# A change to a kernel

A Trainium2 kernel in raw Bass. Each change is traced through the code before it is run; then its result is given, and at the end why.

## The inputs

From the reference program:

~~~python
D_MODEL = 1024
BATCH = 1
SEQ = 256
DEPTH = 1
CHUNK = 64
N_META = 16
Q_BLOCK = 128
SB_HEADS = 8
SB_HEAD_DIM = 64
SB_WIDTH = SB_HEADS * SB_HEAD_DIM
MLA_HEADS = 8
MLA_Q_LORA = 384
MLA_KV_LORA = 256
MLA_NOPE = 64
MLA_ROPE = 32
MLA_V = 64
MLA_WIDTH = MLA_HEADS * MLA_V
ROPE_THETA = 10000.0
N_BRANCH = 2
IN_COLS = 3 * SB_WIDTH + MLA_Q_LORA + MLA_KV_LORA + MLA_ROPE + N_BRANCH * D_MODEL
D_FF = 2816
EPS = 1e-6
NEG_INF = -1e30
PAD_CHUNK_ID = 2 ** 30
N_HEADS = 8
HEAD_DIM = 64
ATTN_WIDTH = N_HEADS * HEAD_DIM
CONV_WIDTH = D_MODEL // 2
CONV_KERNEL = 31
N_EXPERTS = 32
TOP_K = 4
D_EXPERT = D_MODEL
SWIGLU_LIMIT = 7.0
SWIGLU_ALPHA = 1.702
MOE_BLOCK = 128
RMS_EPS = 1e-5
LN_EPS = 1e-5
N_MOD = 6
COL_SIZES = (CONV_WIDTH, CONV_WIDTH,
             ATTN_WIDTH, ATTN_WIDTH, ATTN_WIDTH,
             N_HEADS,
             D_MODEL, D_MODEL)
IN_COLS_2 = sum(COL_SIZES)
_drawn_inputs = setup_inputs
def setup_inputs(seed=0):
    out = dict(first_inputs(seed))
    for name, value in second_inputs(seed + 1).items():
        if name != "x":
            out[name + "_2"] = value
    return out
def setup_inputs(seed=0):
    import zlib
    import numpy as np
    out = dict(_drawn_inputs(seed))
    spreads = {}
    factors = {'ffn1_pre_g': 3.162,
     'ffn1_post_g': 4.167,
     'mix_pre_g': 2.759,
     'b_gate': 7.509,
     'q_norm_g': 8.0,
     'kv_norm_g': 8.0,
     'mix_post_g': 3.677,
     'ffn2_pre_g': 5.335,
     'ffn2_post_g': 7.506,
     'b_ada_2': 3.853,
     'norm1_g_2': 8.0,
     'conv_b_2': 55.12,
     'conv_ln_g_2': 38.978,
     'conv_ln_b_2': 64.0,
     'norm2_g_2': 3.195,
     'b_router_2': 29.313,
     'b_exp_in_2': 23.69,
     'b_exp_out_2': 64.0}
    for name, (base, spread) in spreads.items():
        noise = np.random.default_rng([zlib.crc32(name.encode()), seed]).standard_normal(out[name].shape)
        drawn = base * np.exp(spread * noise) if base else spread * noise
        out[name] = __import__('jax').numpy.asarray(drawn.astype(out[name].dtype))
    for name, factor in factors.items():
        out[name] = (out[name] * factor).astype(out[name].dtype)
    return out
~~~

## The kernel

This version passes the check below. Parts that the changes do not touch are left out, as marked.

~~~python
import concourse.bass as bass
from concourse import mybir
from concourse.alu_op_type import AluOpType as ALU
from contextlib import ExitStack
import numpy as np
P = 128
D = 1024
KD = D // P
SEQ = 256
META = 16
TOK = SEQ + META
FF = 2816
NF = FF // P
# ... lines 14 to 25 left out
PIECE = 2048
BLK = 16
RING = 6
SLOTS = 12
STAGED = 6
PLACE = (3, 4, 5, 2, 1, 0)
SPLIT_BUFS = 3
SLOT_TOK = 64
MIDDLE = E / 2 - 0.5
MAX_BLOCKS = E + SEQ * TOPK // SLOT_TOK
# ... lines 36 to 51 left out
SPLIT_PIECES = (list(range(0, MIX1_AT + MIX1_PROJ)) + list(MIX1_GATES) + list(MIX1_OUT)
                + list(range(FFN2_AT, DENSE)))
ORDER = {p: n for n, p in enumerate(SPLIT_PIECES)}
BUF = {}
# ... lines 56 to 59 left out
    BUF[_p] = (_p - MIX1_GATES[0] + 1) % 2
# ... lines 61 to 67 left out
REST_COLS = 512
RESTS = PIECE // REST_COLS
POOL_PIECES = [p for p in SPLIT_PIECES if p >= MIX2_AT]
# ... lines 71 to 76 left out
    at = 0
# ... lines 78 to 88 left out
    at = 0
# ... lines 90 to 100 left out
        at, n = CONST[name]
# ... lines 102 to 130 left out
def build(nc, xT_in, stream, ada, c_in, cols_in, const_in, w_exp_in, w_exp_out, b_exp, out):
# ... lines 132 to 138 left out
    with ctx:
        def sb(name, shape, dt=f32):
            return ctx.enter_context(nc.sbuf_tensor(name, shape, dt))
        def sem(name):
            return ctx.enter_context(nc.semaphore(name))
        place = [-(-nc.sbuf_base // 64) * 64]
        def at_place(name, shape, dt=f32, over=None):
# ... lines 146 to 150 left out
        res, _ = at_place("res", [P, KD, TOK])
        ring, ring_at = at_place("ring", [P, SLOTS, PIECE])
        nrm, nrm_at = at_place("nrm", [P, KD, TOK])
        sq, sq_at = at_place("sq", [P, KD, TOK])
        ARENA = 16896
        arena, arena_at = at_place("arena", [P, ARENA])
# ... lines 157 to 160 left out
        w_hi, _ = at_place("w_hi", [P, SPLIT_BUFS, PIECE], f32r, over=ring_at + RING * slot_bytes)
        w_lo, _ = at_place("w_lo", [P, SPLIT_BUFS, PIECE], f32r, over=ring_at + (RING + SPLIT_BUFS) * slot_bytes)
# ... lines 163 to 169 left out
        small = sb("small", [P, 512])
        rstd = sb("rstd", [P, TOK])
        rtmp = sb("rtmp", [P, TOK])
# ... lines 173 to 175 left out
        bank = [ctx.enter_context(nc.psum_tensor(f"bank{i}", [P, 512], f32)) for i in range(8)]
        def const(name, lo=0, hi=None, rows=P):
            at, n = CONST[name]
            return cst[0:rows, at + lo:at + (n if hi is None else hi)]
        def vec(name, i=0, n=1, rows=P):
            at, _ = COLS[name]
            return col[0:rows, at + i:at + i + n]
        class Area:
            def __init__(self, whole, at=0):
                self.whole, self.at = whole, at
            def take(self, *shape):
# ... lines 187 to 189 left out
                assert self.at <= self.whole.shape[1], (self.at, self.whole.shape)
                if len(shape) == 2:
                    v = v.rearrange("p (a b) -> p a b", a=shape[0])
                if len(shape) == 3:
# ... lines 194 to 199 stand in the diff
        g1s = sm_area.take(8)
        g2s = sm_area.take(8)
# ... lines 202 to 220 left out
        x_all = arena[:, 0:KD * TOK].rearrange("p (a b) -> p a b", a=KD)
        a.take(2, NF, TOK)
        sig = a.take(2, TOK)
        hid = a.take(TOK)
        ada_w = a.take(2, D)
        c_all = a.take(D)
        ada_t = a.take(D)
        BIAS_AT = ARENA - 3 * D // 2
# ... lines 229 to 234 stand in the diff
        sb_k = a.take(4, TOK)
        sb_v = a.take(3, 512)
        x_mix1 = arena[:, a.at:a.at + KD * TOK].rearrange("p (a b) -> p a b", a=KD)
        lat_sq = arena[:, a.at:a.at + 5 * TOK].rearrange("p (a b) -> p a b", a=5)
# ... lines 239 to 257 left out
        mix_o = graw[:, 0:8, :]
        x_out1 = graw[:, 0:8, :]
        sq_mix = graw[:, 8:16, :]
# ... lines 261 to 273 left out
        x_mix2 = arena[:, a.at:a.at + KD * SEQ].rearrange("p (a b) -> p a b", a=KD)
# ... lines 275 to 296 left out
        S = a.take(2, SLOT_TOK)
# ... lines 298 to 328 left out
        x_in = sem("x_in")
        const_sem = sem("const_in")
        const_rest = sem("const_rest")
        cols_sem = sem("cols_in")
# ... lines 333 to 341 left out
        stored_out = sem("stored_out")
        act_chain = sem("act_chain")
# ... lines 344 to 349 stand in the diff
        x_high = sem("x_high")
        x_split = sem("x_split")
# ... lines 352 to 357 left out
        def bases(*parts):
            at, found = 0, {}
            for name, n in parts:
                found[name] = at
# ... lines 362 to 371 stand in the diff
            proj: bases(("lat", 7), ("qk", 8), ("v", 1), ("uq", 8), ("ukv", 5), ("gates", 16), ("o1", 8),
# ... lines 373 to 381 stand in the diff
        fin_x = sem("fin_x")
        hid_ready = sem("hid_ready")
# ... lines 384 to 386 left out
        w_split = sem("w_split_pool")
        w_lower = sem("w_lower_dve")
        down_ready = sem("down_ready")
# ... lines 390 to 395 stand in the diff
        sp_done = sem("sp_done")
# ... lines 397 to 399 left out
        av_done = sem("av_done")
# ... lines 401 to 410 stand in the diff
        conv_out = sem("conv_out")
# ... lines 412 to 455 left out
        def real(x):
            return x[:, META:TOK]
        block = ctx.enter_context(nc.Block())
        @block.sync
        def _(sp):
# ... lines 461 to 496 left out
            def stage_piece(e, j):
                to, src = stage[:, PLACE[j % STAGED], :], expert_piece(e, j)[1]
                if j >= 8:
                    to = to.rearrange("p (t n) -> p t n", t=2)
                sp.dma_start(to, src).then_inc(slot_in[j], 16)
            for j in (0, 1, 2, 3, 8, 11, 4, 5, 6, 9, 7, 10):
# ... lines 503 to 508 left out
                dst, src = expert_piece(0, j)
# ... lines 510 to 542 left out
        def _(pe):
            mm = nc.tensor.matmul
            pe.wait_ge(const_sem, 16)
            def norm_sum(n, tiles, width, squares=sq):
                for m in range(tiles):
                    pe.wait_ge(n_sq, AT[n_sq][n] + m + 1)
                    last = mm(bank[7][:, 0:width], const("ones"), squares[:, m, 0:width],
                              start=(m == 0), stop=(m == tiles - 1))
                last.then_inc(n_sum, 1)
            def norm_sum_of_two(n, width, squares=sq):
                pe.wait_ge(n_side, AT[n_side][n] + 1)
                mm(bank[7][:, 0:width], const("ones"), squares[:, KD - 2, 0:width], start=True, stop=False)
# ... lines 555 to 560 stand in the diff
            def three(out_, wh, wl, xh, xl, start, stop):
                begin = mm(out_, wh, xh, start=start, stop=False)
                mm(out_, wh, xl, start=False, stop=False)
                return begin, mm(out_, wl, xh, start=False, stop=stop)
            def ffn(f, at, lo):
                w = TOK - lo
                base = f * NF
                def first_tiles():
# ... lines 569 to 571 left out
                    for k in range(KD):
                        pe.wait_ge(x_split, AT[x_split]["f2_pre"] + k + 1)
# ... lines 574 to 657 left out
            def natural(cur, n_k, parts, ready):
# ... lines 659 to 670 left out
                last.then_inc(ready, 1)
# ... lines 672 to 689 left out
                pe.wait_ge(x_split, AT[x_split][n] + k + 1)
                return split_x(k, lo, hi)
# ... lines 692 to 701 stand in the diff
            for i in range(4, 7):
                pe.wait_ge(evac["lat"], (i - 3) if i < 6 else 5)
# ... lines 704 to 714 left out
            for m in range(2):
                pe.wait_ge(n_sq, AT[n_sq]["ckv"] + m + 1)
                last = mm(bank[0][:, 0:TOK], const("ones"), lat_sq[:, 3 + m, :], start=(m == 0), stop=(m == 1))
            last.then_inc(n_sum, 1)
            pe.wait_ge(n_out, AT[n_out]["cq"] + 3)
# ... lines 720 to 724 left out
            pe.wait_ge(n_out, AT[n_out]["ckv"] + 2)
# ... lines 726 to 777 left out
            def pv(h, v, ready, parts):
# ... lines 779 to 870 left out
            out_proj("o1", lambda k: (y_hi[:, k, :], y_lo[:, k, :]), lambda k: (yy_hi[:, k, :], yy_lo[:, k, :]),
                     lambda: pe.wait_ge(y_part["sb"], 4), lambda: pe.wait_ge(y_part["mla"], 4))
            for m in range(KD):
                if m >= 2:
# ... lines 875 to 889 stand in the diff
            for m in range(2, CT):
                pe.wait_ge(evac["conv"], m - 1)
# ... lines 892 to 1061 left out
            width = MAX_BLOCKS + 1
# ... lines 1063 to 1129 left out
        def _(act):
            A = nc.scalar.activation
            act.dma_start(cst[:, 0:NFIRST], const_in[:, 0:NFIRST]).then_inc(const_sem, 16)
            seen = [0]
            def link(ins):
                seen[0] += 1
                ins.then_inc(act_chain, 1)
                act.wait_ge(act_chain, seen[0])
            tables = [None]
            def use(which):
                if tables[0] != which:
                    tables[0] = which
                    if isinstance(which, str):
                        act.preload_act_table_set(which)
                    else:
                        act.preload_act_table(which)
            def squares(n, tiles, src, after=None, first=0):
                for m in range(tiles):
                    if after is not None:
# ... lines 1149 to 1160 stand in the diff
                if last_user(p) is not None:
                    act.wait_ge(freed, n * RING + (RING - 1 + last_user(p) + 2))
                A(w_hi[:, BUF[p], :], ring[:, p % RING, :], ACT.Copy).then_inc(w_high, 1)
            def split_input(n, x, width, lo=0):
                for m in range(KD):
                    act.wait_ge(n_out, AT[n_out][n] + m + 1)
                    A(x_hi[:, m, lo:lo + width], x[:, m, 0:width], ACT.Copy).then_inc(x_high, 1)
                    if m == THIRD and n != "f1_pre":
                        split_piece((MIX1_AT if n == "mix_pre" else FFN2_AT) + 2)
            def shifted(n, shift, to, x, done):
                for m in range(KD):
                    act.wait_ge(n_out, AT[n_out][n] + m + 1)
                    A(to(m), x[:, m, 0:SEQ], ACT.Identity, bias=mod[:, shift + m:shift + m + 1]).then_inc(done, 1)
                    if m == THIRD and n == "n1":
                        split_piece(MIX2_AT + 2)
            def ffn(f, at, w):
                base = f * NF
                def step(j, ready, it=None, split=True):
                    if split:
                        split_piece(at + j + 2, it)
                    act.wait_ge(up_ready, ready)
                    A(sig[:, j % 2, 0:w], bank[(j % 2) * 2][:, 0:w], ACT.Silu).then_inc(exp_ready, 1)
                whole = NF // RING
                if f:
                    for j in range(RING):
                        step(j, base + j + 1, split=(j > 0))
                with act.Fori(f, whole) as it:
                    for j in range(RING):
# ... lines 1189 to 1202 stand in the diff
            use("natural_log_exp_and_others")
            split_piece(FFN1_AT)
            act.wait_ge(const_sem, 16)
            root("f1_pre", TOK, D, "eps1")
            split_input("f1_pre", x_all, TOK)
            split_piece(FFN1_AT + 1)
            use(ACT.Silu)
# ... lines 1210 to 1218 stand in the diff
                if i % 2 == 0 and at + i // 2 + 2 <= last and (at, i) != (MIX1_AT, 0):
                    split_piece(at + i // 2 + 2)
            for i in range(7):
                two_ahead(i, MIX1_AT, MIX1_AT + MIX1_PROJ - 1)
                act.wait_ge(proj, AT[proj]["lat"] + i + 1)
                A(lat[:, i, :], bank[i if i < 4 else i % 2][:, 0:TOK], ACT.Copy).then_inc(evac["lat"], 1)
            act.wait_ge(evac["lat"], 5)
            for i in range(8):
                two_ahead(7 + i, MIX1_AT, MIX1_AT + MIX1_PROJ - 1)
                act.wait_ge(proj, AT[proj]["qk"] + i + 1)
                if i < 4:
                    A(sb_q[:, i, :], bank[2 + i % 2][:, 0:SEQ], ACT.Copy, scale=0.125).then_inc(evac["qk"], 1)
                else:
                    A(sb_k[:, i - 4, :], bank[2 + i % 2][:, 0:TOK], ACT.Copy).then_inc(evac["qk"], 1)
                if i == 2:
                    for m in range(5):
                        lo = META if m < 3 else 0
                        A(lat_sq[:, m, 0:TOK - lo], lat[:, m, lo:TOK], ACT.Square).then_inc(n_sq, 1)
            split_piece(MIX1_GATES[0])
            root("cq", SEQ, 384, "eps1")
            act.wait_ge(n_out, AT[n_out]["cq"] + 3)
# ... lines 1240 to 1253 left out
            def gate_evac(i, which):
                act.wait_ge(proj, AT[proj][which] + i + 1)
                if which == "gates":
                    A(graw[:, i, :], bank[6 + i % 2][:, 0:SEQ], ACT.Identity,
                      bias=vec("b_gate", i)).then_inc(evac[which], 1)
# ... lines 1259 to 1316 left out
            for h in range(HEADS):
# ... lines 1318 to 1321 left out
                act.wait_ge(soft["mla"]["pt"], h + 1)
                if h >= 2:
                    act.wait_ge(soft["mla"]["pv"], h - 1)
                A(pt_sb[0:META, h % 2, 384:640], bank[3][0:META, 0:256], ACT.Copy)\
                    .then_inc(soft["mla"]["pt_a"], 1)
                y_evac(h - 1, yy_hi, soft["mla"]["pv"], soft["mla"]["y"])
            y_evac(HEADS - 1, yy_hi, soft["mla"]["pv"], soft["mla"]["y"])
# ... lines 1329 to 1334 stand in the diff
                act.wait_ge(evac["o1"], m + 1)
                A(x_hi[:, m, 0:SEQ], x_out1[:, m, :], ACT.Copy).then_inc(x_high, 1)
            for m in range(KD):
                if m % 2 == 0:
                    split_piece(MIX1_OUT[5] + m // 2 if m < 4 else FFN2_AT + (m - 4) // 2)
                if m == 3:
# ... lines 1341 to 1360 stand in the diff
                A(x_mix2[:, m, 0:SEQ], x_mix2[:, m, 0:SEQ], ACT.Identity, bias=mod[:, m:m + 1])\
                    .then_inc(x_whole, 1)
            use(ACT.Sigmoid)
# ... lines 1364 to 1375 left out
            A(lft[0:8, :], lft[0:8, :], ACT.Ln, bias=const("one", rows=8)).then_inc(evac["f"], 1)
            for i in range(8):
                two_ahead(i, MIX2_AT + CT, DENSE)
                if i == 4:
                    act.wait_ge(logf_t, 1)
                    A(lfn[:, :, :].rearrange("p a b -> p (a b)"), bank[2][:, 0:16], ACT.Copy).then_inc(logf_n, 1)
# ... lines 1382 to 1459 left out
            A(xg, bank[7][:, :], ACT.Copy).then_inc(m_xg, 1)
            act.wait_ge(m_xt, 1)
            A(xT[:, :, :, :].rearrange("p a b c -> p (a b c)"), bank[1][:, :], ACT.Copy).then_inc(m_xts, 1)
# ... lines 1463 to 1465 left out
            with act.Fori(0, n_blocks) as g:
                act.wait_ge(m_gl, g + 1)
                A(eg, gl, ACT.Sigmoid, scale=1.702).then_inc(m_eg, 1)
                act.wait_ge(m_gath, g + 2)
                act.wait_ge(m_xt, g + 1)
                A(xg, bank[0][:, :], ACT.Copy).then_inc(m_xg, 1)
                act.wait_ge(m_hmt, g + 1)
                A(hmT[:, :, :, :].rearrange("p a b c -> p (a b c)"), bank[4][:, :], ACT.Copy).then_inc(m_hms, 1)
                act.wait_ge(m_xt, g + 2)
                act.wait_ge(m_comb, g * 2 + 2)
                A(ST[:, :, :].rearrange("p a b -> p (a b)"), bank[0][:, 0:256], ACT.Copy).then_inc(m_sts, 1)
                act.wait_ge(m_y, g + 1)
                A(ye, bank[5][:, :], ACT.Copy).then_inc(m_ys, 1)
            use("natural_log_exp_and_others")
            for n, m in enumerate(FIN_ORDER):
                act.wait_ge(fin_x, n + 1)
                A(sq[:, n, 0:SEQ], fin[:, m, :], ACT.Square).then_inc(n_sq, 1)
            root("final", SEQ, D, "eps2")
# ... lines 1484 to 1495 stand in the diff
            pool.wait_ge(order_ready, 1)
# ... lines 1497 to 1500 left out
            with pool.Fori(1, E) as e:
                before = nc.snap(cum, engines=[ENG.Pool])
                for j in range(SLOTS):
                    pool.wait_ge(slot_in[j], e * 16 + (loaded[j] + 16))
                    pool.wait_ge(freed, before * SLOTS + (DENSE + RING + 1 - SLOTS + j))
                    pool.sem_inc(may_move, 1)
                    nc.gpsimd.tensor_copy(ring[:, j, :], stage[:, PLACE[j % STAGED], :]).then_inc(in_place, 1)
# ... lines 1508 to 1510 left out
        def _(dve):
            V = nc.vector
            seen = [0]
            def link(ins, *waits):
                seen[0] += 1
                ins.then_inc(dve_chain, 1)
                dve.wait_ge(dve_chain, seen[0])
            def mark(ins):
                seen[0] += 1
                ins.then_inc(dve_chain, 1)
            def settle():
                dve.wait_ge(dve_chain, seen[0])
            def stt(out_, in0, scalar, in1, op0, op1):
                return V.scalar_tensor_tensor(out=out_, in0=in0, scalar=scalar, in1=in1, op0=op0, op1=op1)
# ... lines 1525 to 1528 left out
            tt = V.tensor_tensor
            dve.sem_inc(freed, RING - 1)
            dve.sem_inc(hid_ready, 2)
            dve.sem_inc(down_out, 2)
            for s in (hid_split, m_acc):
                dve.sem_inc(s, 1)
            def rest(p):
                dve.wait_ge(w_high, ORDER[p] + 1)
                tt(w_lo[:, BUF[p], :], ring[:, p % RING, :], w_hi[:, BUF[p], :].bitcast(f32), ALU.subtract)\
                    .then_inc(w_lower, 1)
            dve.wait_ge(cols_sem, 16)
            mark(ts(half_f1, vec("f1_post", 0, 8), 0.5, None, ALU.mult))
            mark(ts(half_f2, vec("f2_post", 0, 8), 0.5, None, ALU.mult))
            def normed(n, tiles, src, gain, dst, then=lambda m: None):
                dve.wait_ge(n_rs, AT[n_rs][n] + 1)
                for m in range(tiles):
                    s = src(m)
                    stt(dst(m), s, gain(m), rstd[:, 0:s.shape[1]], ALU.mult, ALU.mult).then_inc(n_out, 1)
# ... lines 1547 to 1564 stand in the diff
                    tt(x_lo[:, m, lo:lo + width], x[:, m, 0:width], x_hi[:, m, lo:lo + width].bitcast(f32),
                       ALU.subtract).then_inc(x_split, 1)
                return of
            def add_squares(n, m, width, squares=sq):
                if not 1 <= m < KD - 1:
                    return
                dve.wait_ge(n_sq, AT[n_sq][n] + m + 1)
                if m > 1:
                    dve.wait_ge(dve_chain, added[n])
                s = squares[:, m, 0:width]
                last = tt(s, s, squares[:, m - 1, 0:width], ALU.add)
                if m == KD - 2:
                    last.then_inc(n_side, 1)
# ... lines 1578 to 1588 stand in the diff
                if n:
                    dve.wait_ge(ada_used, n)
                V.tensor_tensor_reduce(out=ada_t, in0=ada_w[:, n % 2, :], in1=c_all, scale=1.0, scalar=0.0,
                                       op0=ALU.mult, op1=ALU.add,
                                       accum_out=mod[:, n:n + 1]).then_inc(ada_used, 1)
            def ffn(f, at, w):
                base = f * NF
                def hidden(j):
# ... lines 1597 to 1599 left out
                    tt(hid[:, 0:w], sig[:, i, 0:w], bank[2 * i + 1][:, 0:w], ALU.mult).then_inc(hid_ready, 1)
# ... lines 1601 to 1604 left out
                    tt(lo, hid[:, 0:w], hi.bitcast(f32), ALU.subtract).then_inc(hid_split, 1)
# ... lines 1606 to 1613 left out
                m = 0
                for i in range(NF // 2):
# ... lines 1616 to 1622 stand in the diff
                    elif 3 <= i < 9:
                        split_bias(i - 3)
            def split_bias(n):
# ... lines 1626 to 1629 left out
                if n == 1:
                    link(tt(b_raw[three, :], b_raw[three, :], bias[three, :], ALU.subtract))
                if n in (2, 3):
                    rows = mid if n == 2 else low
                    link(V.tensor_copy(bias[rows, :], b_raw[rows, :]))
                if n == 4:
                    link(tt(b_raw[low, :], b_raw[low, :], bias[low, :], ALU.subtract))
# ... lines 1637 to 1647 stand in the diff
            normed("cq", 3, lambda m: lat[:, m, META:TOK], lambda m: vec("q_g", m), lambda m: lat[:, m, META:TOK])
            normed("ckv", 2, lambda m: lat[:, 3 + m, :], lambda m: vec("kv_g", m), lambda m: lat[:, 3 + m, :])
            rest(MIX1_GATES[1])
            dve.wait_ge(const_rest, 16)
            mark(tt(lat[:, 5, :], lat[:, 5, :], const("cos"), ALU.mult))
            mark(tt(lat[:, 6, :], lat[:, 6, :], const("sin"), ALU.mult))
            settle()
            tt(lat[:, 5, :], lat[:, 5, :], lat[:, 6, :], ALU.add).then_inc(roped, 1)
# ... lines 1656 to 1660 left out
            tt(uq[:, 4:6, :], uq[:, 4:6, :], uq[:, 6:8, :], ALU.add).then_inc(roped, 1)
# ... lines 1662 to 1719 left out
                V.tensor_copy(pt_sb[:, h % 2, 0:384], bank[2][:, 0:384]).then_inc(soft["mla"]["pt_v"], 1)
# ... lines 1721 to 1726 left out
            def gated(n, gr, tmp, to, then=lambda m: None):
                for m in range(KD):
# ... lines 1729 to 1736 left out
                    tt(to[:, m, 0:SEQ], tmp[:, 0, :], tmp[:, 1, :], ALU.add).then_inc(evac[n], 1)
# ... lines 1738 to 1741 left out
            def behind_o1(m):
                lower_x1(m)
                if m in (1, 3, 5):
                    rest(MIX1_OUT[2 + m // 2])
            gated("o1", graw, mtmp, x_out1, behind_o1)
            for p, tiles in ((MIX1_OUT[5], (1,)), (MIX1_OUT[6], (2,)), (MIX1_OUT[7], (3,)), (FFN2_AT, (4, 5)),
# ... lines 1748 to 1770 stand in the diff
            def shifted_lower(m):
# ... lines 1772 to 1779 stand in the diff
                    .then_inc(evac["conv"], 1)
            dve.wait_ge(evac["f"], 1)
            stt(lf[0:8, :], lf[0:8, :], 0.0, lft[0:8, :], ALU.min, ALU.subtract).then_inc(logf_ready, 1)
# ... lines 1783 to 1785 left out
            def conv_taps(n):
                for _ in range(n):
# ... lines 1788 to 1796 left out
                    else:
                        dve.wait_ge(dve_chain, tap_end[m])
                        if k < CONV_K - 1:
                            mark(stt(conv_acc[m], x, w, conv_acc[m], ALU.mult, ALU.add))
                        else:
                            stt(cv[:, m, :], x, w, conv_acc[m], ALU.mult, ALU.add).then_inc(conv_done, 1)
# ... lines 1803 to 1936 left out
                return V.tensor_scalar(to[0:3 * E, :], const("ones", 0, SLOT_TOK, 3 * E),
                                       cst[0:3 * E, bass.ds(e_ + CONST["eye3"][0], 1)], None, ALU.mult)
# ... lines 1939 to 1943 left out
            V.tensor_scalar(onehot1[0:3 * E, :], const("ones", 0, SLOT_TOK, 3 * E), const("eye3", 0, 1, 3 * E), None,
                            ALU.mult).then_inc(m_oh1, 1)
            width = MAX_BLOCKS + 1
# ... lines 1947 to 2021 left out
    at = np.cumsum([0, 512, 512, 512, 384, 256, 32, 2048])
# ... lines 2023 to 2035 left out
    at = np.cumsum([0, 512, 512, 512, 512, 512, 8, 1024, 1024])
# ... lines 2037 to 2076 left out
~~~

## The check

Each version is built for the chip and then run in the instruction-level simulator with its race detector on. The run must end, and the outputs must be finite and agree with the reference within bounds. A version can fail by a data race, a semaphore race, a deadlock, NaN or inf, wrong values, a read of memory that it has not written, or a refusal by the build. The simulator fills memory that was never written with NaN and refuses most reads of bytes that still belong to an earlier tile. The race detector takes semaphore waits and drains, with what follows from them, as order. Queue order serves between TensorE's matmuls and transposes, except in the row-tile case below; on another engine it does not order a compute instruction's write after an earlier compute instruction's read, whatever the distance. It also counts as data races, when nothing orders them, two engines on one PSUM bank and 32-partition quadrant, reads included; two matmuls from different row tiles of one tiling mode into one bank and quadrant; and two Pool instructions in which different Q7 cores both read or both write the same 16 partitions, the cores being counted from each operand's start partition. A wait on an engine's compute instruction covers its earlier compute instructions. Most reads of SBUF or PSUM bytes last written under another tensor's name are refused, padding included.

## Change 1, to the kernel above

~~~diff
--- before.py
+++ after.py
@@ -194,6 +194,7 @@
                     v = v.rearrange("p (a b c) -> p a b c", a=shape[0], b=shape[1])
                 return v
         sm_area = Area(small)
+        a_sum = small[:, 152:152 + TOK]
         half_f1 = sm_area.take(8)
         half_f2 = sm_area.take(8)
         mod = sm_area.take(48)
@@ -229,6 +230,8 @@
         bias, _ = at_place("bias", [P, 3 * D], bf16, over=arena_at + BIAS_AT * 4)
         b_raw = arena[:, BIAS_AT - 3 * D:BIAS_AT]
         assert 2 * NF * TOK <= BIAS_AT - 3 * D
+        last_prod = sig[:, 0, :]
+        r1, s2 = (arena[:, (2 * NF - i) * TOK:(2 * NF - i + 1) * TOK] for i in (2, 1))
         a = Area(arena)
         lat = a.take(7, TOK)
         sb_q = a.take(4, SEQ)
@@ -344,6 +347,16 @@
         dve_chain = sem("dve_chain")
         n_sq = sem("norm_squares")
         n_side = sem("squares_added")
+        n_u = sem("scaled_output")
+        n_add = sem("squares_adding")
+        c_side = sem("scaled_squares_added")
+        b_side = sem("products_added")
+        b_last = sem("last_product")
+        more_sums = sem("scaled_square_and_product_sum")
+        new_sum = sem("residual_square_sum")
+        pool_steps = sem("pool_steps")
+        even_updated = sem("residual_even")
+        odd_updated = sem("residual_odd")
         n_sum = sem("norm_sum")
         n_rs = sem("norm_rstd")
         n_out = sem("normed")
@@ -362,10 +375,12 @@
                 at += n
             return found
         AT = {
-            n_sq: bases(("f1_pre", 8), ("f1_post", 8), ("mix_pre", 8), ("cq", 3), ("ckv", 2), ("mix_post", 8),
-                        ("f2_pre", 8), ("f2_post", 8), ("n1", 8), ("ln_var", 4), ("n2", 8), ("final", 8)),
-            n_sum: bases(*((n, 1) for n in ("f1_pre", "f1_post", "mix_pre", "cq", "ckv", "mix_post", "f2_pre",
-                                            "f2_post", "n1", "ln_mean", "ln_var", "n2", "final"))),
+            n_sq: bases(("f1_pre", 8), ("f1_post", 8), ("cq", 3), ("ckv", 2), ("mix_post", 8),
+                        ("f2_post", 8), ("ln_var", 4), ("n2", 8), ("final", 8)),
+            n_sum: bases(*((n, 1) for n in ("f1_pre", "f1_post", "cq", "ckv", "mix_post", "f2_post", "ln_mean",
+                                            "ln_var", "n2", "final"))),
+            n_rs: bases(*((n, 1) for n in ("f1_pre", "f1_post", "mix_pre", "cq", "ckv", "mix_post", "f2_pre",
+                                           "f2_post", "n1", "ln_var", "n2", "final"))),
             n_side: bases(("f1_post", 1), ("mix_post", 1), ("f2_post", 1), ("n2", 1)),
             n_out: bases(("f1_pre", 8), ("mix_pre", 8), ("cq", 3), ("ckv", 2), ("f2_pre", 8), ("n1", 8),
                          ("ln_var", 4), ("n2", 8)),
@@ -373,9 +388,8 @@
                         ("w1", 8), ("conv", 4), ("f", 1), ("qk2", 8), ("v2", 1), ("gates2", 16), ("o2", 8),
                         ("w2", 8)),
         }
-        AT[n_rs] = {n: v - (v > AT[n_sum]["ln_mean"]) for n, v in AT[n_sum].items() if n != "ln_mean"}
+        BOUNDARIES = {"f1_post": 0, "mix_post": 1, "f2_post": 2}
         AT[x_split] = bases(("f1_pre", KD), ("mix_pre", KD), ("w1", KD), ("f2_pre", KD), ("n1", KD), ("w2", KD))
-        updated = {n: sem(f"residual_{n}") for n in ("f1", "m1", "f2", "m2")}
         up_ready = sem("up_ready")
         exp_ready = sem("exp_ready")
         c_silu = sem("c_silu")
@@ -390,6 +404,7 @@
         down_out = sem("down_out")
         evac = {n: sem(f"evac_{n}") for n in ("lat", "qk", "v", "uq", "ukv", "gates", "o1", "w1",
                                               "conv", "qk2", "v2", "f", "gates2", "o2", "w2")}
+        OUT = {"f1_post": (down_out, 2), "mix_post": (evac["w1"], 0), "f2_post": (down_out, 2 + KD)}
         roped = sem("roped")
         z_ready = sem("z_ready")
         e_done = sem("e_done")
@@ -401,10 +416,9 @@
         y_out = sem("y_out")
         y_part = {n: sem(f"y_lower_{n}") for n in ("sb", "mla")}
         soft = {k: {n: sem(f"{n}_{k}") for n in ("scores", "maxed", "exped", "normed", "pt", "pt_v", "pt_a",
-                                                 "pv", "y")} for k in ("mla", "fa")}
+                                                 "pv", "y") if (k, n) != ("fa", "pt_a")} for k in ("mla", "fa")}
         gates_ready = sem("gates_ready")
         conv_sig = sem("conv_sig")
-        conv_in = sem("conv_in")
         conv_done = sem("conv_done")
         ln_in = sem("ln_in")
         ln_sigmoid = sem("ln_sigmoid")
@@ -555,6 +569,22 @@
                 pe.wait_ge(n_sq, AT[n_sq][n] + KD)
                 mm(bank[7][:, 0:width], const("ones"), squares[:, KD - 1, 0:width], start=False,
                    stop=True).then_inc(n_sum, 1)
+            def boundary_sums(n, width, squares, added):
+                i = BOUNDARIES[n]
+                ones, y, c, b = const("ones"), bank[7][:, 0:width], bank[0][:, 0:width], bank[1][:, 0:width]
+                pe.wait_ge(n_side, AT[n_side][n] + 1)
+                mm(y, ones, squares[:, (KD - 2) % 3, 0:width], start=True, stop=False)
+                pe.wait_ge(c_side, i + 1)
+                mm(c, ones, squares[:, 3 + (KD - 2) % 3, 0:width], start=True, stop=False)
+                pe.wait_ge(n_sq, AT[n_sq][n] + KD)
+                mm(y, ones, squares[:, (KD - 1) % 3, 0:width], start=False, stop=True).then_inc(n_sum, 1)
+                pe.wait_ge(b_side, i + 1)
+                mm(b, ones, added, start=True, stop=False)
+                pe.wait_ge(OUT[n][0], OUT[n][1] + KD)
+                mm(c, ones, squares[:, 3 + (KD - 1) % 3, 0:width], start=False, stop=True).then_inc(more_sums, 1)
+                pe.wait_ge(b_last, i + 1)
+                mm(b, ones, last_prod[:, 0:width], start=False, stop=True).then_inc(more_sums, 1)
+                keep_running(12)
             def keep_running(n, idle=bank[6]):
                 for _ in range(n):
                     mm(idle[:, 0:P], const("ones"), const("ones"), start=True, stop=True)
@@ -692,10 +722,7 @@
             norm_sum("f1_pre", KD, TOK)
             keep_running(10)
             ffn(0, FFN1_AT, 0)
-            norm_sum_of_two("f1_post", TOK)
-            keep_running(10)
-            norm_sum("mix_pre", KD, TOK)
-            keep_running(10)
+            boundary_sums("f1_post", TOK, sq, sq[:, 6, :])
             pe.wait_ge(const_rest, 16)
             cur = Cursor(MIX1_AT)
             four_tiles(cur, [bank[i][:, 0:TOK] for i in range(4)], "mix_pre", 0, TOK, range(4), w_lower, ORDER, 1)
@@ -875,15 +902,9 @@
                     pe.wait_ge(evac["w1"], m - 1)
                 tile(cur, bank[4 + m % 2][:, 0:SEQ], (lambda k: split_x(k, 0, SEQ)) if m else
                      lambda k: split_x_first("w1", k, 0, SEQ), KD, proj)
-            norm_sum_of_two("mix_post", SEQ, sq_mix)
-            keep_running(10)
-            norm_sum("f2_pre", KD, SEQ)
-            keep_running(10)
+            boundary_sums("mix_post", SEQ, sq_mix, sq_mix[:, 6, :])
             ffn(1, FFN2_AT, META)
-            norm_sum_of_two("f2_post", SEQ)
-            keep_running(10)
-            norm_sum("n1", KD, SEQ)
-            keep_running(10)
+            boundary_sums("f2_post", SEQ, sq, sq[:, 6, 0:SEQ])
             cur = Cursor(MIX2_AT)
             x2 = lambda k: split_x(k, 0, SEQ)
             four_tiles(cur, [bank[i][:, 0:SEQ] for i in range(4)], "n1", 0, SEQ, (1, 3), w_split, POOL_ORDER, RESTS)
@@ -1149,12 +1170,22 @@
                         act.wait_ge(after, m + 1)
                     s = src(m)
                     A(sq[:, first + m, 0:s.shape[1]], s, ACT.Square).then_inc(n_sq, 1)
-            def root(n, width, mean, eps, ps=None):
+            def root(n, width, mean, eps, ps=None, to=rstd):
                 use("natural_log_exp_and_others")
                 act.wait_ge(n_sum, AT[n_sum][n] + 1)
                 ps = bank[7] if ps is None else ps
                 link(A(rtmp[:, 0:width], ps[:, 0:width], ACT.Ln, scale=1.0 / mean, bias=const(eps)))
+                A(to[:, 0:width], rtmp[:, 0:width], ACT.Exp, scale=-0.5).then_inc(n_rs, 1)
+            def root_of_new(i, width, eps):
+                act.wait_ge(new_sum, i + 1)
+                link(A(rtmp[:, 0:width], a_sum[:, TOK - width:TOK], ACT.Ln, scale=1.0 / D, bias=const(eps)))
                 A(rstd[:, 0:width], rtmp[:, 0:width], ACT.Exp, scale=-0.5).then_inc(n_rs, 1)
+            def post_tile(i, m, b, gain, to, squares):
+                if m >= 3:
+                    act.wait_ge(n_add, i * 10 + 2 * (m - 2))
+                A(squares[:, m % 3, 0:b.shape[1]], b, ACT.Square).then_inc(n_sq, 1)
+                A(to, b, ACT.Copy, scale=gain).then_inc(n_u, 1)
+                return A(squares[:, 3 + m % 3, 0:b.shape[1]], b, ACT.Square, scale=gain)
             def split_piece(p, it=None):
                 n = 0 if it is None else it
                 act.wait_ge(slot_in[p % RING], 16 * n + 16 * loads_of(p))
@@ -1189,14 +1220,15 @@
                         step(j, it * RING + (base + j + 1), it)
                 for j in range(whole * RING, NF):
                     step(j, base + j + 1)
+                use("natural_log_exp_and_others")
+                half = half_f2 if f else half_f1
                 m = 0
                 for i in range(NF, FFN_PIECES):
                     split_piece(at + i + 2)
                     while m < KD and (m + 1) * NF <= (i - NF + 1) * BLK:
                         act.wait_ge(down_ready, f * KD + m + 1)
-                        b = bank[4 + m % 2][:, 0:w]
-                        A(sq[:, m, 0:w], b, ACT.Square).then_inc(n_sq, 1)
-                        A(nrm[:, m, 0:w], b, ACT.Copy).then_inc(down_out, 1)
+                        post_tile(2 * f, m, bank[4 + m % 2][:, 0:w], half[:, m:m + 1], nrm[:, m, 0:w], sq)\
+                            .then_inc(down_out, 1)
                         m += 1
             act.wait_ge(x_in, 16)
             squares("f1_pre", KD, lambda m: res[:, m, :])
@@ -1210,9 +1242,8 @@
             act.wait_ge(c_sem, 16)
             A(c_all, c_all, ACT.Silu).then_inc(c_silu, 1)
             ffn(0, FFN1_AT, TOK)
-            root("f1_post", TOK, D, "eps1")
-            squares("mix_pre", KD, lambda m: res[:, m, :], updated["f1"])
-            root("mix_pre", TOK, D, "eps1")
+            root("f1_post", TOK, D, "eps1", to=r1)
+            root_of_new(0, TOK, "eps1")
             split_input("mix_pre", x_mix1, TOK)
             act.wait_ge(const_rest, 16)
             def two_ahead(i, at, last):
@@ -1329,6 +1360,8 @@
             open_gates("gates", graw, range(0, 2))
             split_piece(MIX1_OUT[1])
             open_gates("gates", graw, range(2, KD))
+            use("natural_log_exp_and_others")
+            act.wait_ge(cols_sem, 16)
             for m in range(KD):
                 if m % 2 == 0 and m:
                     split_piece(MIX1_OUT[m // 2 + 1])
@@ -1341,20 +1374,17 @@
                     split_piece(MIX1_OUT[7])
                 act.wait_ge(x_split, AT[x_split]["w1"] + KD)
                 act.wait_ge(proj, AT[proj]["w1"] + m + 1)
-                b = bank[4 + m % 2][:, 0:SEQ]
-                A(sq_mix[:, m, :], b, ACT.Square).then_inc(n_sq, 1)
-                A(mix_o[:, m, :], b, ACT.Copy).then_inc(evac["w1"], 1)
-            root("mix_post", SEQ, D, "eps1")
-            squares("f2_pre", KD, lambda m: real(res[:, m, :]), updated["m1"])
-            root("f2_pre", SEQ, D, "eps1")
+                post_tile(1, m, bank[4 + m % 2][:, 0:SEQ], vec("mix_post", m), mix_o[:, m, :], sq_mix)\
+                    .then_inc(evac["w1"], 1)
+            root("mix_post", SEQ, D, "eps1", to=r1)
+            root_of_new(1, SEQ, "eps1")
             split_input("f2_pre", x_all, SEQ, META)
             use(ACT.Silu)
             act.wait_ge(c_sem, 32)
             A(c_all, c_all, ACT.Silu).then_inc(c_silu, 1)
             ffn(1, FFN2_AT, SEQ)
-            root("f2_post", SEQ, D, "eps1")
-            squares("n1", KD, lambda m: real(res[:, m, :]), updated["f2"])
-            root("n1", SEQ, D, "eps2")
+            root("f2_post", SEQ, D, "eps1", to=r1)
+            root_of_new(2, SEQ, "eps2")
             shifted("n1", 0, lambda m: x_hi[:, m, 0:SEQ], x_mix2, x_high)
             for m in range(KD):
                 act.wait_ge(x_split, AT[x_split]["n1"] + m + 1)
@@ -1484,12 +1514,49 @@
         @block.gpsimd
         def _(pool):
             loaded = [16 * ROUNDS if s < RING else 0 for s in range(SLOTS)]
-            for p in POOL_PIECES:
+            gt = nc.gpsimd.tensor_tensor
+            steps = [0]
+            def step(ins):
+                steps[0] += 1
+                ins.then_inc(pool_steps, 1)
+            def rest(p):
                 pool.wait_ge(w_high, ORDER[p] + 1)
                 for c in range(0, PIECE, REST_COLS):
-                    nc.gpsimd.tensor_tensor(w_lo[:, BUF[p], c:c + REST_COLS], ring[:, p % RING, c:c + REST_COLS],
-                                            w_hi[:, BUF[p], c:c + REST_COLS].bitcast(f32),
-                                            ALU.subtract).then_inc(w_split, 1)
+                    gt(w_lo[:, BUF[p], c:c + REST_COLS], ring[:, p % RING, c:c + REST_COLS],
+                       w_hi[:, BUF[p], c:c + REST_COLS].bitcast(f32), ALU.subtract).then_inc(w_split, 1)
+            def product(i, m, u, r, prod, added):
+                pool.wait_ge(n_u, i * KD + m + 1)
+                if m == 0:
+                    step(gt(added, u, r, ALU.mult))
+                    return
+                pool.wait_ge(pool_steps, steps[0])
+                step(gt(prod, u, r, ALU.mult))
+                pool.wait_ge(pool_steps, steps[0])
+                last = gt(added, added, prod, ALU.add)
+                if m == KD - 2:
+                    last.then_inc(b_side, 1)
+                else:
+                    step(last)
+            def update_odd(n, u, into, width):
+                pool.wait_ge(n_rs, AT[n_rs][n] + 1)
+                for m in range(1, KD, 2):
+                    step(gt(u(m), u(m), r1[:, 0:width], ALU.mult))
+                    pool.wait_ge(pool_steps, steps[0])
+                    gt(into(m), into(m), u(m), ALU.add).then_inc(odd_updated, 1)
+            pool.wait_ge(x_in, 16)
+            for m in range(KD - 1):
+                product(0, m, nrm[:, m, :], res[:, m, :], sq[:, 7, :], sq[:, 6, :])
+            update_odd("f1_post", lambda m: nrm[:, m, :], lambda m: res[:, m, :], TOK)
+            for m in range(KD - 1):
+                product(1, m, mix_o[:, m, :], real(res[:, m, :]), sq_mix[:, 7, :], sq_mix[:, 6, :])
+            update_odd("mix_post", lambda m: mix_o[:, m, :], lambda m: real(res[:, m, :]), SEQ)
+            for m in range(KD - 1):
+                product(2, m, nrm[:, m, 0:SEQ], real(res[:, m, :]), sq[:, 7, 0:SEQ], sq[:, 6, 0:SEQ])
+                if m >= KD - 3:
+                    rest(POOL_PIECES[m - KD + 3])
+            update_odd("f2_post", lambda m: nrm[:, m, 0:SEQ], lambda m: real(res[:, m, :]), SEQ)
+            for p in POOL_PIECES[2:]:
+                rest(p)
             for j in range(SLOTS):
                 pool.wait_ge(slot_in[j], loaded[j] + 16)
                 pool.sem_inc(in_place, 1)
@@ -1547,18 +1614,35 @@
                     if m:
                         then(m - 1)
                 then(tiles - 1)
-            def residual(n, src, gain, into, upd):
+            def last_product(n, u, r):
+                dve.wait_ge(n_u, (BOUNDARIES[n] + 1) * KD)
+                tt(last_prod[:, 0:u.shape[1]], u, r, ALU.mult).then_inc(b_last, 1)
+            def boundary(n, pre, width, u, into, gain, dst, then):
+                i = BOUNDARIES[n]
+                t, ss = s2[:, 0:width], a_sum[:, TOK - width:TOK]
                 dve.wait_ge(n_rs, AT[n_rs][n] + 1)
-                at = seen[0]
-                def add(m):
-                    dve.wait_ge(dve_chain, at + m + 1)
-                    tt(into(m), into(m), src(m), ALU.add).then_inc(upd, 1)
+                dve.wait_ge(more_sums, 2 * i + 1)
+                link(tt(t, bank[0][:, 0:width], r1[:, 0:width], ALU.mult))
+                dve.wait_ge(more_sums, 2 * i + 2)
+                link(stt(t, bank[1][:, 0:width], 2.0, t, ALU.mult, ALU.add))
+                link(tt(t, t, r1[:, 0:width], ALU.mult))
+                tt(ss, ss, t, ALU.add).then_inc(new_sum, 1)
+                def update(m):
+                    link(tt(u(m), u(m), r1[:, 0:width], ALU.mult))
+                    tt(into(m), into(m), u(m), ALU.add).then_inc(even_updated, 1)
+                update(0)
+                dve.wait_ge(n_rs, AT[n_rs][pre] + 1)
                 for m in range(KD):
-                    s = src(m)
-                    mark(stt(s, s, gain(m), rstd[:, 0:s.shape[1]], ALU.mult, ALU.mult))
+                    if m % 2:
+                        dve.wait_ge(odd_updated, 4 * i + m // 2 + 1)
+                    else:
+                        if m:
+                            update(m)
+                        dve.wait_ge(even_updated, 4 * i + m // 2 + 1)
+                    stt(dst(m), into(m), gain(m), rstd[:, 0:width], ALU.mult, ALU.mult).then_inc(n_out, 1)
                     if m:
-                        add(m - 1)
-                add(KD - 1)
+                        then(m - 1)
+                then(KD - 1)
             def lower(n, x, width, lo=0):
                 def of(m):
                     dve.wait_ge(x_high, AT[x_split][n] + m + 1)
@@ -1578,11 +1662,23 @@
                 else:
                     mark(last)
                     added[n] = seen[0]
+            def add_post_squares(n, m, width, squares=sq):
+                if not 1 <= m < KD - 1:
+                    return
+                i = BOUNDARIES[n]
+                if m > 1:
+                    dve.wait_ge(n_add, i * 10 + 2 * (m - 1))
+                for at, ready, count, side in ((0, n_sq, AT[n_sq][n], n_side), (3, *OUT[n], c_side)):
+                    dve.wait_ge(ready, count + m + 1)
+                    s = squares[:, at + m % 3, 0:width]
+                    last = tt(s, s, squares[:, at + (m - 1) % 3, 0:width], ALU.add)
+                    last.then_inc(side if m == KD - 2 else n_add, 1)
             added = {}
             rest(FFN1_AT)
             normed("f1_pre", KD, lambda m: res[:, m, :], lambda m: vec("f1_pre", m), lambda m: x_all[:, m, :],
                    lower("f1_pre", x_all, TOK))
             rest(FFN1_AT + 1)
+            V.tensor_copy(a_sum, bank[7][:, 0:TOK])
             dve.wait_ge(c_silu, 1)
             def ada_tile(n):
                 dve.wait_ge(ada_in[n % 2], 16 * (n // 2 + 1))
@@ -1616,7 +1712,7 @@
                     if at + NF + i + 2 in DVE_PIECES:
                         rest(at + NF + i + 2)
                     while (m + 1) * NF <= i * BLK:
-                        add_squares("f2_post" if f else "f1_post", m, w)
+                        add_post_squares("f2_post" if f else "f1_post", m, w)
                         m += 1
                     if f == 0:
                         ada_tile(NF + i)
@@ -1637,11 +1733,9 @@
                 if n == 5:
                     V.tensor_copy(bias[low, :], b_raw[low, :]).then_inc(bias_split, 1)
             ffn(0, FFN1_AT, TOK)
-            residual("f1_post", lambda m: nrm[:, m, :], lambda m: half_f1[:, m:m + 1], lambda m: res[:, m, :],
-                     updated["f1"])
-            dve.wait_ge(updated["f1"], KD)
-            normed("mix_pre", KD, lambda m: res[:, m, :], lambda m: vec("mix_pre", m), lambda m: x_mix1[:, m, :],
-                   lower("mix_pre", x_mix1, TOK))
+            last_product("f1_post", nrm[:, KD - 1, :], res[:, KD - 1, :])
+            boundary("f1_post", "mix_pre", TOK, lambda m: nrm[:, m, :], lambda m: res[:, m, :],
+                     lambda m: vec("mix_pre", m), lambda m: x_mix1[:, m, :], lower("mix_pre", x_mix1, TOK))
             for p in range(2, MIX1_PROJ):
                 rest(MIX1_AT + p)
             rest(MIX1_GATES[0])
@@ -1748,23 +1842,19 @@
                              (FFN2_AT + 1, (6,))):
                 rest(p)
                 for m in tiles:
-                    add_squares("mix_post", m, SEQ, sq_mix)
-            residual("mix_post", lambda m: mix_o[:, m, :], lambda m: vec("mix_post", m),
-                     lambda m: real(res[:, m, :]), updated["m1"])
-            dve.wait_ge(updated["m1"], KD)
-            normed("f2_pre", KD, lambda m: real(res[:, m, :]), lambda m: vec("f2_pre", m),
-                   lambda m: x_all[:, m, 0:SEQ], lower("f2_pre", x_all, SEQ, META))
+                    add_post_squares("mix_post", m, SEQ, sq_mix)
+            last_product("mix_post", mix_o[:, KD - 1, :], real(res[:, KD - 1, :]))
+            boundary("mix_post", "f2_pre", SEQ, lambda m: mix_o[:, m, :], lambda m: real(res[:, m, :]),
+                     lambda m: vec("f2_pre", m), lambda m: x_all[:, m, 0:SEQ], lower("f2_pre", x_all, SEQ, META))
             dve.wait_ge(c_silu, 2)
             ffn(1, FFN2_AT, SEQ)
+            last_product("f2_post", nrm[:, KD - 1, 0:SEQ], real(res[:, KD - 1, :]))
             dve.wait_ge(ada_used, ADA_TILES)
             link(tt(mod, mod, vec("b_ada", 0, 48), ALU.add))
             link(ts(g1s, mod[:, 8:16], 1.0, None, ALU.add))
             link(ts(g2s, mod[:, 32:40], 1.0, None, ALU.add))
             mark(tt(g1s, g1s, vec("n1_g", 0, 8), ALU.mult))
             mark(tt(g2s, g2s, vec("n2_g", 0, 8), ALU.mult))
-            residual("f2_post", lambda m: nrm[:, m, 0:SEQ], lambda m: half_f2[:, m:m + 1],
-                     lambda m: real(res[:, m, :]), updated["f2"])
-            dve.wait_ge(updated["f2"], KD)
             mark(V.memset(ca[:, :, 0:CONV_K - 1], 0.0))
             V.tensor_copy(ident_b[:, :], const("ident")).then_inc(masks_ready, 1)
             V.tensor_copy(causal_b[:, :], const("causal")).then_inc(masks_ready, 1)
@@ -1772,8 +1862,8 @@
                 dve.wait_ge(x_high, AT[x_split]["n1"] + m + 1)
                 stt(x_lo[:, m, 0:SEQ], x_mix2[:, m, :], mod[:, m:m + 1], x_hi[:, m, 0:SEQ].bitcast(f32),
                     ALU.add, ALU.subtract).then_inc(x_split, 1)
-            normed("n1", KD, lambda m: real(res[:, m, :]), lambda m: g1s[:, m:m + 1], lambda m: x_mix2[:, m, :],
-                   shifted_lower)
+            boundary("f2_post", "n1", SEQ, lambda m: nrm[:, m, 0:SEQ], lambda m: real(res[:, m, :]),
+                     lambda m: g1s[:, m:m + 1], lambda m: x_mix2[:, m, :], shifted_lower)
             for m in range(CT):
                 dve.wait_ge(conv_sig, m + 1)
                 tt(ca[:, m, CONV_K - 1:], bank[2 * (m % 2)][:, 0:SEQ], csg[:, m % 2, :], ALU.mult)\
~~~

### Trace

1. The hunks, in order.
 - `a_sum` is columns 152..423 of `small`.
 - `last_prod` is `sig[:, 0, :]`. `r1` and `s2` are arena tiles 42 and 43.
 - Ten semaphores are added (`n_u`, `n_add`, `c_side`, `b_side`, `b_last`, `more_sums`, `new_sum`, `pool_steps`, `even_updated`, `odd_updated`). `updated`, `conv_in` and the "fa" `pt_a` go.
 - The bases of `n_sq`, `n_sum` and `n_rs` are rewritten; `BOUNDARIES` and `OUT` are new.
 - PE: `boundary_sums` on banks 7, 0, 1 replaces two norm sums at three places.
 - ACT: `root` gains `to`; `root_of_new` and `post_tile` are new.
 - Pool: `product` and `update_odd` come before and between the `rest` pieces.
 - DVE: `last_product`, `boundary`, `add_post_squares` and a copy of bank 7 to `a_sum`; `residual` goes.

2. Space. `2 * NF * TOK` is 2*22*272 = 11968. So `r1` is 11424..11695, `s2` is 11696..11967, and `sig[:, 0, :]` is 11968..12239. `b_raw` starts at 16896-1536-3072 = 12288, clear of all three. `x_mix1` starts at 1904+1024+1088+1536 = 5552 and ends at 7728, also clear. Where `graw` and the second mixer's tiles lie is in lines left out, as are the later takes from `small`; no verdict is drawn from them.

3. Counts. `n_rs` gets one from each `root` and each `root_of_new`: f1_pre 0, f1_post 1, mix_pre 2, cq 3, and so on, matching the new bases. `n_sum` has f1_pre 0, f1_post 1, cq 2, matching `boundary_sums`, which increments it once. `more_sums` rises by 2 per boundary, and the waits are 2i+1 and 2i+2. These agree.

4. The ring of three squares. Can ACT overwrite a slot too early? Tile m=3 writes slot 0, which holds tile 0; its reader is the add of m=1. ACT waits for `n_add` at `i * 10 + 2 * (m - 2)` = 2, both adds of m=1. Tile 5 waits for 6, tile 7 for 10. The adds m=1..5 give 10, and m=6 goes to `n_side` and `c_side`. At m=6 the sums stand in slots 0 and 3, and tile 7 lies in 1 and 4. PE reads `(KD - 2) % 3` = 0 and `(KD - 1) % 3` = 1, plus 3 for the scaled ones. Right.

5. The banks. Does the copy of bank 7 to `a_sum` collide? DVE issues it after `normed`, which waited on `n_rs`, hence after ACT's Ln. The next PE write to bank 7 waits on `n_side`, a later DVE instruction. Bank 0 is written after `c_side`, by which time DVE has finished the hidden tiles, which themselves follow the Silu reads. DVE reads bank 0 after `more_sums` 2i+1, while PE may be in bank 1, a different bank. The next projection writes banks 0 and 1 after `x_split`, later than DVE's reads. No conflict there.

6. Operand legality. `stt(t, bank[1], 2.0, t, ...)` has one PSUM input, as has the product with bank 0; the Trainium skill allows VectorE one PSUM tensor input. The Pool operands (`nrm`, `res`, `sq`, `graw`, `r1`) are all SBUF. The algebra, old sum + r1*(2*b + r1*c), is the square sum of res + r1*u. That holds.

7. Pool's own order. `product` waits on `pool_steps` before each reuse of `prod` and `added`, and `update_odd` waits between multiply and add. Both are needed, since GpSimd program order is no completion order. At m=6 the add goes to `b_side`, and DVE's `update(0)` follows `more_sums` 2i+2, which follows `b_side`. So the even tiles of u are not overwritten before Pool has read them.

8. Now the odd tiles, under the same question. `update_odd` writes u(1), u(3), u(5), u(7) and res of those. Who reads them first? Pool's products read 1, 3 and 5, and the `pool_steps` wait before the add of m=6 covers those reads. Tile 7 is not one of Pool's: the loop is `range(KD - 1)`. It is read by DVE: `last_product("f1_post", nrm[:, KD - 1, :], res[:, KD - 1, :])`, whose tt increments `b_last`.

9. Is Pool's write of tile 7 held until `b_last`? `update_odd` waits only on `pool.wait_ge(n_rs, AT[n_rs][n] + 1)` and its own `pool_steps`. For f1_post that is `n_rs` >= 2. Going back: ACT's Exp follows its Ln, and the Ln waits on `n_sum` >= 2. In `boundary_sums` that increment sits on `mm(y, ..., stop=True)`, before `pe.wait_ge(b_side, i + 1)` and before `pe.wait_ge(b_last, i + 1)`. Its earlier waits are `n_side`, `c_side` and `n_sq`.

10. Could `n_side` or `c_side` carry the order from DVE? They come from `add_post_squares` at m=6. With NF=22 and BLK=16, m=6 runs when 7*22 = 154 <= 16*i, so at i=10, inside `ffn`. For f=0 an `ada_tile(NF + i)` follows, and only after `ffn` returns comes `last_product`. So both increments precede that read on DVE; a wait on them covers earlier instructions, not this later one. `n_sq` and `n_u` come from ACT and say nothing of it.

11. The remaining paths. ACT's `root("f1_post", ..., to=r1)` waits on nothing of DVE's beyond `post_tile`'s `n_add` (10 at m=7), also before `last_product`. `root_of_new` does depend on `b_last` through `new_sum`, but it raises `n_rs` to 3, and Pool waits for 2. Pool's later waits inside `update_odd` are only on itself. Nothing orders DVE's read of `nrm[:, 7]` and `res[:, 7]` against Pool's m=7 multiply into `nrm[:, 7]` and add into `res[:, 7]`.

12. The other two boundaries have the same shape. For mix_post it is `mix_o[:, 7]`. For f2_post Pool also runs two `rest` pieces, which wait on `w_high` from ACT, not on DVE.

13. Other places, briefly. The dropped wait before `memset(ca...)` is replaced in effect: `last_product` waits for `n_u` = 24, after the last down matmul. Every wait in the new chain has an increment reachable without a cycle: `b_last` needs only `n_u`, and `odd_updated` needs only `n_rs`.

14. Weighing. The race on tile 7 is present in all three boundaries whatever the timing. Pool handles tiles 1, 3 and 5 first, so the values may well come out right, but the detector asks for a semaphore path and there is none. A numeric or deadlock fault was not found. The forecast is a data race between DVE's `last_product` and Pool's `update_odd`, first met at f1_post.

Verdict before the run: it fails with a data race (chance of passing: 6 in 100).

### Result

The version failed with a data race.

~~~text
RaceCondition: Single-core race (core 0)
WRITE(nrm_51) without proper synchronization with prior op READ(nrm_51) which is DVE instruction #199, but this WRITE is only synchronized with DVE instructions through #196.
Prior Instruction I-8371 : DVE TensorTensor wait:S[scaled_output]>=8 out=[dt.float32@arena_53_set+11968:[[16896, 128], [1, 272]]] in=[dt.float32@nrm_51_set+1904:[[2176, 128], [1, 272]], dt.float32@res_49_set+1904:[[2176, 128], [1, 272]]] op=AluOpType.mult  update:S[last_product]++1
Current Instruction I-7620 :  PL TensorTensor out=[dt.float32@nrm_51_set+1904:[[2176, 128], [1, 272]]] in=[dt.float32@nrm_51_set+1904:[[2176, 128], [1, 272]], dt.float32@arena_53_set+11424:[[16896, 128], [1, 272]]] op=AluOpType.mult  update:S[pool_steps]++1
~~~

## Trying a fix

Steps 8 to 11 found this fault. READ(nrm_51) at offset 1904 is tile 7 (7*272), DVE instruction #199, raising last_product to Pool's WRITE of the same tile. Pool is ordered only through #196. Step 12's two sibling boundaries share `update_odd`, so one wait there mends all three.

~~~diff
--- before.py
+++ after.py
@@ -1541,4 +1541,6 @@
                 pool.wait_ge(n_rs, AT[n_rs][n] + 1)
                 for m in range(1, KD, 2):
+                    if m == KD - 1:
+                        pool.wait_ge(b_last, BOUNDARIES[n] + 1)
                     step(gt(u(m), u(m), r1[:, 0:width], ALU.mult))
                     pool.wait_ge(pool_steps, steps[0])
~~~

`b_last` rises once per boundary, on the DVE product that reads both `u` and `res` of tile 7, so counts 1, 2 and 3 order that read before Pool's multiply and add. The product waits only for `n_u`, from ACT, so no cycle arises. The remaining risk is a second fault hidden behind the first, chiefly an overlap with left-out arena or `small` tiles, above all near the f2_post boundary. Chance of passing: 77 in 100.

The patched version passed the check.

The patched version passed, so the run confirms that the `b_last` wait closes this race and that no second fault stands behind it in the check; it was not run on a chip. The patch cures the fault: only Pool's tile 7 is held, tiles 1, 3 and 5 still start on `n_rs`, and nothing of the change is given up. The f2_post overlap that the forecast feared did not show. The shared `update_odd` leaves no other place to mend.

## Why change 1 failed

By the check's text, a wait on an engine's compute instruction covers its earlier compute instructions, not a later one such as `last_product`. Before the change `residual` did both the scaling and the add on DVE, linked by `dve_chain`, and Pool touched neither `nrm` nor `res`. On a chip nothing would stop DVE from reading an already scaled tile; Pool's work on tiles 1, 3 and 5 comes first and makes that less likely; not run.

The trace in hindsight. The forecast before the first run was right. Step 9 decided it: the `n_sum` increment stands before PE waits on `b_last`. Steps 8, 10 and 11 closed the other paths. Step 2 left the place of `graw` and the later `small` takes open, and step 13 on `memset(ca...)` rests on a placement not printed; the patched version, which adds only the `b_last` wait, settles these for the check. Step 12's races at the other two boundaries were not reported, since the run stopped at the first; the wait stands in the function that all three call. With it, the last of the four `odd_updated` increments of each boundary needs `b_last` as well as the `n_rs` of step 13, still without a cycle.

To carry over. When a change splits a read-only loop and an in-place update loop across two engines, list who reads each tile, the last one included, and check that the updater's write is ordered after that very read, directly or through other engines, and not only after an earlier instruction of the reader's engine.
